# A change to a kernel

A Trainium2 kernel in raw Bass. Each change is traced through the code before it is run; then its result is given, and at the end why.

## The inputs

From the reference program:

~~~python
D_MODEL = 1024
BATCH = 1
SEQ = 256
DEPTH = 2
CHUNK = 64
N_META = 16
Q_BLOCK = 128
PAD = Q_BLOCK - N_META
N_A_LAYERS = DEPTH // 2
N_B_LAYERS = DEPTH - N_A_LAYERS
RMS_EPS = 1e-6
GN_EPS = 1e-5
ROPE_THETA = 10000.0
MASK_VALUE = -1e30
RET_HEADS = 4
RET_QK_DIM = D_MODEL // RET_HEADS
RET_V_DIM = 2 * D_MODEL // RET_HEADS
RET_IN = 2 * RET_HEADS * RET_QK_DIM + 2 * RET_HEADS * RET_V_DIM
MLA_HEADS = 8
MLA_NOPE = 128
MLA_ROPE = 64
MLA_V = 128
MLA_Q_RANK = 768
MLA_KV_RANK = 512
FFN_HIDDEN = ((8 * D_MODEL + 3 * 256 - 1) // (3 * 256)) * 256
DEPTH_2 = 1
H_A = 8
HD_A = 64
W_A = H_A * HD_A
MOBA_BLOCK = 256
MOBA_TOPK = 3
Q_CHUNK = 64
NUM_BUCKETS = 32
MAX_EXACT = NUM_BUCKETS // 2
MAX_DISTANCE = 128
H_B = 4
HD_B = 128
W_B = H_B * HD_B
CONV_K = 4
DN_CHUNK = 64
N_GROUPS = 4
EXPERTS_PER_GROUP = 8
TOPK_IN_GROUP = 2
D_FF_EXPERT = 256
D_IN = 3 * W_A + 4 * W_B + 2 * H_B + 2 * D_MODEL
N_MOD = 6
EPS = 1e-6
NEG = -1e30
_drawn_inputs = setup_inputs
def setup_inputs(seed=0):
    out = dict(first_inputs(seed))
    for name, value in second_inputs(seed + 1).items():
        if name != "x":
            out[name + "_2"] = value
    return out
def setup_inputs(seed=0):
    import zlib
    import numpy as np
    out = dict(_drawn_inputs(seed))
    spreads = {}
    factors = {'norm_mix_g': 3.749,
     'norm_ffn_g': 4.391,
     'ret_gn_g': 8.0,
     'mla_norm_kv_g': 8.0,
     'mla_kv_a_norm_g': 8.0,
     'mla_q_a_norm_g': 8.0,
     'rel_bias_2': 3.152,
     'final_norm_w_2': 7.78,
     'norm1_w_2': 8.0,
     'norm2_w_2': 4.781,
     'b_mod_2': 3.458,
     'onorm_w_2': 8.0,
     'b_rg_2': 8.0,
     'b_re_2': 23.304}
    for name, (base, spread) in spreads.items():
        noise = np.random.default_rng([zlib.crc32(name.encode()), seed]).standard_normal(out[name].shape)
        drawn = base * np.exp(spread * noise) if base else spread * noise
        out[name] = jnp.asarray(drawn.astype(out[name].dtype))
    for name, factor in factors.items():
        out[name] = (out[name] * factor).astype(out[name].dtype)
    return out
~~~

## The kernel

This version passes the check below. Parts that the changes do not touch are left out, as marked.

~~~python
import numpy as np
import concourse.bass as bass
from concourse import mybir
from concourse.alu_op_type import AluOpType as ALU
from contextlib import ExitStack
F32 = mybir.dt.float32
F32R = mybir.dt.float32r
I32 = mybir.dt.int32
ACT = mybir.ActivationFunctionType
AX = mybir.AxisListType
D = 1024
KD = 8
NMETA = 16
# ... lines 14 to 24 left out
def dense_plan():
    plan = []
    def serial(mat, ks, ms):
        for m in ms:
# ... lines 29 to 43 left out
    for layer in range(2):
# ... lines 45 to 56 left out
        w13 = [(f"w{a}_{layer}", m) for m in range(KH) for a in (1, 3)]
# ... lines 58 to 70 left out
    for up in ("up_b", "up_a"):
        outer(4, [(up, m) for m in range(4)])
        serial(up, 4, range(4, 8))
# ... lines 74 to 150 left out
        self.queue, self.sems, self.n = queue, sems, [0] * len(sems)
    def load(self, slot, out, in_, *after):
        self.n[slot] += 16
        sem, n = self.sems[slot], self.n[slot]
        self.queue.silent(lambda e: e.dma_start(out, in_).then_inc(sem, 16), *after)
        self.busy[0] = max(self.busy[0], self.queue.clock + 1.0) + width(out) * out.shape[0] * 4 / 360e3
        WHEN[sem.name, n] = self.busy[0] + 1.5
        return sem, n
# ... lines 159 to 162 left out
class Program:
    def __init__(self, nc, ctx, io):
# ... lines 165 to 169 left out
        self.bank_free = [[] for _ in range(8)]
# ... lines 171 to 187 left out
    def now(self):
        return [(q.sem, q.count) for q in (self.pe, self.act, self.dve, self.pool)]
# ... lines 190 to 242 left out
    def step(self, lane):
        gens = self.lanes[lane]
        got = next(gens[0][0], "end")
# ... lines 246 to 258 left out
    def polls(self):
        for _ in range(STEPS[self.phase]):
# ... lines 261 to 266 left out
    def need(self, given, *lanes):
        while not given():
            self.force(*lanes)
    def drain(self, *but):
        while any(v for k, v in self.lanes.items() if k not in but):
            self.force(*(k for k in self.lanes if k not in but))
    def until(self, *toks):
        t = when(list(toks))
        while self.pe.clock + 0.3 < t and self.poll(t - 0.2):
            pass
# ... lines 277 to 365 left out
    def wanted(self, x, k):
        while x[k] is None:
# ... lines 368 to 462 left out
def layer0(p):
# ... lines 464 to 466 left out
    for n, size in (("q1", NT), ("q2", NT), ("k1", NT), ("k2", NT)):
        pair = []
        for i in range(2):
            t, at = p.place(f"{n}_{i}", [size], at)
# ... lines 471 to 477 left out
    on, at = p.place("on", [3, 512], at)
# ... lines 479 to 510 left out
    xs = []
    for k in range(KD):
        norm.fast(h[:, k, :], (p.sq, sq), hin[k])
        xs.append((x[0][:, k, :], x[1][:, k, :],
# ... lines 515 to 637 left out
    for hd in range(4):
# ... lines 639 to 642 left out
        if hd == 0:
            p.groups([0, 1, 2, 3], NT, xs, [take] * 4)
            p.need(lambda: "C" in box0, "norm")
        for b in range(4):
            if hd:
                p.group(b, NT, xs, take)
# ... lines 649 to 655 left out
        for m in range(4):
# ... lines 657 to 660 left out
            p.group(m, NT, xs, evac_v)
        p.need(lambda: past["z"] >= hd, "attention")
        for m in range(4):
# ... lines 664 to 668 left out
            p.group(m, NT, xs, evac_g)
        box_g = box["g"]
    xs, norm = residual(p, zs, NT, 0, [(p.xa, "norm_ffn0", 0)])
    p.drain("lo")
    return xs[0], norm
def residual(p, x, n, c0, nexts):
    norm = Norm(p, p.acc, p.sq, n, D, 1e-6)
    xs = [Parts(KD, "lo") for _ in nexts]
    def evac(m, b, tok):
# ... lines 678 to 681 left out
        for i, ((hi, lo), g, skip) in enumerate(nexts):
            gm = p.g(g)[:, m:m + 1]
            hk, lk = hi[:, m, 0:n - skip], lo[:, m, 0:n - skip]
            p.cut(xs[i], m, hk, lk, hm[:, skip:n], t, g=gm)
# ... lines 686 to 688 left out
    return xs, norm
def ffn(p, xs, norm, n, c0, nexts, at):
# ... lines 691 to 719 left out
    p.groups([0, 1, 2, 3], n, xs, [lambda b, tok, i=i: evac(i // 2, i % 2, b, tok) for i in range(4)])
# ... lines 721 to 723 left out
    for i in range(4, 2 * KH):
        p.group(b, n, xs, lambda b, tok: evac(i // 2, i % 2, b, tok))
        b = (b + 1) % 6
    if nexts is None:
# ... lines 728 to 732 left out
        xs, xd, na, nb = final_residual(p, ts)
        p.need(lambda: xs[0], "lo")
        xs[0] = (xs[0][0], xs[0][1], [xs[0][2], sh])
        return xs, xd, na, nb
# ... lines 737 to 741 left out
def layer1(p, xq, xkv, norm):
# ... lines 743 to 759 left out
    ex, at = p.place("ex", [2, 416], at)
    mx, at = p.place("mx", [2, 8], at)
    pt1, at = p.place("pt1", [2, 384], at)
    pt0, _ = p.place("pt0", [2, NX], p.acc2_at)
# ... lines 764 to 870 left out
    def attend(h):
# ... lines 872 to 888 left out
        for i, (o, n) in enumerate(((0, 144), (144, 272))):
            te.append(p.a(ex[:, i2, o:o + n], sm[:, i2, o:o + n], ACT.Exp, t, ptf[i2], scale=SC,
# ... lines 891 to 894 left out
        for i, (o, n) in enumerate(((0, 144), (144, 272))):
            tn.append(p.ts(dve, ex[:, i2, o:o + n], ex[:, i2, o:o + n], mx[:, i2, 6 + i:7 + i], None, ALU.mult,
                           None, t))
        yield tn
        p.tr(bank[6][:, 0:128], ex[:, i2, 16:144], p.ident, tn[0], free[6])
        p.tr(bank[7][0:16, 0:128], ex[:, i2, 0:16], p.ident, free[7])
        p.tr(bank[6][:, 128:256], ex[:, i2, 160:288], p.ident, tn[1])
        p.tr(bank[6][:, 256:384], ex[:, i2, 288:416], p.ident)
        t = p.tr(bank[7][0:16, 128:256], ex[:, i2, 144:160], p.ident, last=True)
# ... lines 904 to 941 left out
    xs, norm = residual(p, os_, NX, NMETA, [(p.xa, "norm_ffn1", 0)])
    p.drain("lo")
    return xs[0], norm
class Modulation:
# ... lines 946 to 955 left out
    def load(self, i):
        if i < self.limit and i not in self.inn:
            r, k = divmod(i, 8)
            c = r % 2 * (CW // 2)
            self.inn[i] = self.ring.load(i % 4, self.bufs[i % 4][:, :], self.p.io["wm"][r // 2 * 8 + k][:, c:c + CW // 2],
                                         self.free.get(i - 4), self.p.scratch_free)
# ... lines 962 to 967 left out
    def slabs(self):
        p = self.p
        bank = p.bank[7]
        while self.step < self.limit:
# ... lines 972 to 1006 left out
                    p.mod_done[r // 2] = t
                    self.turned = r + 1
MOD0, MODP = 32, 0
LATE = 3.0
MOBA = 0.0
DLT = 0.0
def bias_table(p, at):
    rb, at = p.place("rb", [8 + 768], at)
    row, at = p.place("brow", [384], at)
    s = Ring(p.sp, [p.sem("s_rb"), p.sem("s_rb2"), p.sem("s_skew")])
    t1 = s.load(0, rb[0:32, 0:8], p.io["relb"])
    t2 = s.load(1, rb[0:32, 8:776], p.io["onehot"])
    yield [t1, t2]
    t = p.mm(p.bank[7][0:8, 0:384], rb[0:32, 0:8], rb[0:32, 8:392], True, True, t1, t2, p.bank_free[7], last=True)
    t = p.stt(p.dve, row[0:8, :], p.bank[7][0:8, 0:384], 8.0, rb[0:8, 392:776], ALU.mult, ALU.add, t)
    p.bank_free[7] = [t]
    skew = p.io["skew"]
    src = row[0:8, :].unsqueeze(1).to_broadcast([8, 128, 384])
    p.skewed = s.load(2, bass.AP(tensor=skew.tensor, offset=0, ap=[[128 * 385, 8], [385, 128], [1, 384]]), src, t)
    p.outs.append(p.skewed)
def final_residual(p, ts):
    n = NX
    na, nb = Norm(p, p.acc, p.sq, n, D, 1e-6), Norm(p, p.acc2, p.sq2, n, D, 1e-6)
    xs, xd = Parts(KD, "lo"), [None] * KD
    hi, lo = p.xd
    def evac(m, b, tok):
        hm = p.h[:, m, NMETA:NT]
        t = p.tt(p.dve, hm, p.bank[b][:, 0:n], hm, ALU.add, tok)
        p.bank_free[b] = [t]
        na.add(hm, t, p.acc_free)
        read = na.read
        def then(u):
            xs[m] = (hi[:, m, :], lo[:, m, :], u)
            t = p.ts(p.dve, hm, hm, p.g("final_g")[:, m:m + 1], None, ALU.mult, None, u, read)
            nb.add(hm, t, p.acc_free)
            xd[m] = t
        p.cut(xs, m, hi[:, m, 0:n], lo[:, m, 0:n], hm, t, p.fab_done, g=p.fa[:, m:m + 1], then=then)
    p.groups([0, 1, 2, 3], n, ts, [lambda b, tok, m=m: evac(m, b, tok) for m in range(4)])
    for m in range(4, 8):
        p.group(m % 4, n, ts, lambda b, tok: evac(m, b, tok))
    return xs, xd, na, nb
def modulation_columns(p):
    m = p.modc
    hi, lo = p.xd
    t = p.ts(p.dve, p.fa[:, :], m[:, 8:16], 1.0, None, ALU.add, None, *p.mod_done)
    t = p.tt(p.dve, p.a1[:, :], p.fa[:, :], p.g("norm1"), ALU.mult, t)
    u = p.tt(p.dve, p.fa[:, :], p.a1[:, :], p.g("final_g"), ALU.mult, t)
    t = p.ts(p.dve, p.a2[:, :], m[:, 32:40], 1.0, None, ALU.add, None)
    t = p.tt(p.dve, p.a2[:, :], p.a2[:, :], p.g("norm2"), ALU.mult, t)
    v = p.ts(p.dve, p.g1h[:, :], m[:, 16:24], 0.5, None, ALU.mult, None)
    p.fab_done = [t, u, v]
    def shift(*after):
        two = m[:, 0:8].unsqueeze(2).to_broadcast([128, 8, 2])
# ... lines 1060 to 1066 stand in the diff
    for n in ("vb", "kbg", "kd", "PTd", "N", "T", "Tt"):
        bufs[n], at = p.place(n, [2, 4, 128], at)
    kq_at = at
    kq, at = p.place("kq", [8, NX], at)
    vf_at = at
    vf, at = p.place("vf", [4, NX], at)
    c0 = at
    pad, at = p.place("pad", [8, 260], at)
    rr, at = p.place("rr", [2 * NX], at)
    sd, at = p.place("convt", [4, NX], at)
    Bm, ct = p.place("Bm", [2, 4, 128], c0)
    Y, ct = p.place("Y", [2, 4, 128], ct)
    DD, ct = p.place("DD", [512], ct)
    masks, ct = p.place("masks", [1024], ct)
    assert ct <= at
    eg_at = at
    eg, at = p.place("eg", [2, 512], at)
    qa, at = p.place("qa", [4, NX], at)
    ka, at = p.place("ka", [4, NX], at)
    zs, at = p.place("zs", [4, NX], at)
    tk, at = p.place("tk", [24, 8], at)
    mx, at = p.place("mxa", [2, 8], at)
    end_at = at
    cst, at = p.place("cst3", [256], at)
    ss, at = p.place("ss", [2, NX], at)
    vat, _ = p.place("vat", [2, 512], p.acc2_at)
    sm, ct = p.place("sma", [2, 384], vf_at)
    bias = [p.place("bias0", [NX], ct)[0]]
    pt, ct = p.place("pta", [2, 384], kq_at)
    bias.append(p.place("bias1", [NX], ct)[0])
    ct = p.acc_at
    for i in range(2):
        b_, ct = p.place(f"bias{2 + i}", [NX], ct)
        bias.append(b_)
    yah, _ = p.place("yah", [4, NX], eg_at, F32R)
    yal, _ = p.place("yal", [4, NX], end_at, F32R)
    oT, _ = p.place("oT", [4, NX], s0)
    oss, _ = p.place("oss", [2, 2, NX], s0 + 4096)
    ybh, _ = p.place("ybh", [4, NX], s0 + 12288, F32R)
    ybl, _ = p.place("ybl", [4, NX], s0 + 8192, F32R)
    bas, _ = p.place("bas", [NX], p.xa_at + 16 * NX * 4)
    gates, _ = p.place("gates", [16, NX], p.xa_at)
    h1h, bt = p.place("h1h", [8, NX], p.xb_at, F32R)
    h1l, bt = p.place("h1l", [8, NX], bt, F32R)
    wba, bt = p.place("wba", [64], bt)
    wbah, bt = p.place("wbah", [64], bt, F32R)
    wbal, bt = p.place("wbal", [64], bt, F32R)
    start = p.scratch_free
    ring = Ring(p.sp, [p.sem(f"s_b2{i}") for i in range(2)])
    cin = ring.load(0, cst[:, :], io["cst3"][:, 0:256], start)
    win = ring.load(1, wba[:, :], io["wba"], start)
    mat = lambda name: (cst if C3OFF[name] < 256 else masks)[:, (C3OFF[name] + (0 if C3OFF[name] < 256 else -256)):][
        :, 0:128]
    box = {}
    R, Rp = rr[:, 0:NX], rr[:, NX:2 * NX]
    def factors():
        yield lambda: [na.last, nb.last] if nb.k == KD else None
        o = bank[7]
        for i, acc in enumerate((p.acc2, p.acc2, p.acc, p.acc)):
            d = p.mm(o[:, i:i + 1], acc[:, 128 * (i % 2):128 * (i % 2) + 128], p.ones[:, 0:1], True, True, na.last,
                     nb.last, free[7] if i == 0 else None, last=i == 3)
# ... lines 1128 to 1193 left out
    p.groups([0, 1, 2, 3], NX + 2, xs, [lambda b, tok, i=i: evac_conv(0, i, b, tok, True) for i in range(4)])
    h1 = Parts(KD, "h10", "h11", "h12", "h13")
    tmp, _ = p.place("h1tmp", [4, NX], s0)
    def materialise(k):
        i = k % 4
        yield lambda: [box["RR"], xd[k]] if "RR" in box and xd[k] else None
        after = [xd[k], box.get(("sf", i)), start, box["RR"]]
# ... lines 1201 to 1219 left out
    for i in range(4):
        p.group((4, 5, 0, 1)[i], NX + 2, xs, lambda b, tok: evac_conv(2, i, b, tok, True))
# ... lines 1222 to 1229 left out
        p.mm(out, wbah[:, 8 * k:8 * k + 8], hi, k == 0, False, tok, tw, free[0])
        p.mm(out, wbah[:, 8 * k:8 * k + 8], lo, False, False)
        x = p.mm(out, wbal[:, 8 * k:8 * k + 8], hi, False, k == 7, last=k == 7)
    x = p.a(bas[0:8, :], out, ACT.Copy, x)
    free[0] = [x]
    box["ba"] = x
    p.group(1, NX, h1, lambda b, tok: evac_conv(1, 2, b, tok))
    p.group(2, NX, h1, lambda b, tok: evac_conv(1, 3, b, tok))
    p.xx = [p.tt(pool, p.h[:, k, NMETA:NT], p.h[:, k, NMETA:NT], R, ALU.mult, xd[k], box["x", k], box["R"])
            for k in range(KD)]
    p.xx_done = p.xx[-1]
    n = [3]
    def tile(x, done):
        p.group(n[0] % 4, NX, x, done)
        n[0] += 1
    def evac_z(i, b, tok):
        z = p.a(zs[:, i, :], bank[b][:, 0:NX], ACT.Tanh, tok, start, scale=0.5)
        t["z", i] = p.stt(dve, zs[:, i, :], zs[:, i, :], 1.0, bank[b][:, 0:NX], ALU.add, ALU.mult, z)
        free[b] = [t["z", i]]
    gt, dn = {}, {}
    def evac_gate(i, b, tok):
        gt[i] = p.a(gates[:, i, :], bank[b][:, 0:NX], ACT.Tanh, tok, scale=0.5)
        free[b] = [gt[i]]
    p.phase = 6
    p.later = {"moba0": MOBA, "moba1": MOBA, "d0": DLT, "d1": DLT, "scan": DLT}
    ya = Parts(4, "moba0", "moba1")
    biases = Ring(p.sp, [p.sem(f"s_bias{i}") for i in range(4)])
    for e in range(2):
        p.spawn(f"moba{e}", moba(p, e, d, qa, ka, vat, bias, biases, sm, mx, pt, yah, yal, ya, dn))
    def evac_qk(key, dst, b, tok):
        dn[key] = free[b] = p.a(dst, bank[b][:, 0:NX], ACT.Copy, tok, start)
        free[b] = [dn[key]]
    def evac_va(i, b, tok):
        dn["v", i] = p.a(vat[:, i, :], bank[b][:, :], ACT.Copy, tok, p.acc_free, box["R"], start)
        free[b] = [dn["v", i]]
    evacs = {"z": evac_z, "g": evac_gate, "q": lambda i, b, tok: evac_qk(("q", i), qa[:, i, :], b, tok),
             "k": lambda i, b, tok: evac_qk(("k", i), ka[:, i, :], b, tok)}
    for j, c in enumerate(ORDER):
        if c == "v":
            p.wide([n[0] % 4, (n[0] + 1) % 4], h1, evac_va)
            n[0] += 2
        else:
            i = ORDER[:j].count(c)
            tile(h1, lambda b, tok: evacs[c](i, b, tok))
    mh, bt = p.place("mh", [8, NX], p.xb_at, F32R)
    ml, bt = p.place("ml", [8, NX], bt, F32R)
    half, ms = {}, Parts(8, "ms")
    def evac_b(i, b, tok):
        g = gates[:, 8 + i, :]
        half[i] = p.stt(dve, g, g, 1.0, bank[b][:, 0:NX], ALU.add, ALU.mult, tok, gt[8 + i])
        free[b] = [half[i]]
    def evac_a(i, b, tok):
        g = gates[:, i, :]
        x = p.stt(dve, g, g, 1.0, bank[b][:, 0:NX], ALU.add, ALU.mult, tok, gt[i])
# ... lines 1284 to 1289 stand in the diff
        yield x
        x = p.tt(dve, ml[:, i, :], gates[:, i, :], mh[:, i, :].bitcast(F32), ALU.subtract, x)
        ms[i] = (mh[:, i, :], ml[:, i, :], x)
    for ups, evac in ((d.yb, evac_b), (ya, evac_a)):
        p.groups([0, 1, 2, 3], NX, ups, [lambda b, tok, i=i, evac=evac: evac(i, b, tok) for i in range(4)])
        for i in range(4, 8):
            p.group(i % 4, NX, ups, lambda b, tok, evac=evac: evac(i, b, tok))
    p.drain("ms")
    p.acc_free = p.now()
    return ms
def moba(p, e, d, qa, ka, vat, bias, biases, sm, mx, pt, yah, yal, ya, dn):
    dve, bank, free = p.dve, p.bank, p.bank_free
    b, r = 4 + e, slice(64 * e, 64 * e + 64)
    spans = ((0, 128), (128, 256))
    tr = pv = None
    yield lambda: d.room()
    room = d.room()
    got = {}
    def load(hp, *after):
        if hp < 4:
            i = 2 * (hp % 2) + e
            src = bass.AP(tensor=p.io["skew"].tensor, offset=127 + (2 * hp + e) * 128 * 385, ap=[[384, 128], [1, 256]])
            got[hp] = biases.load(i, bias[i][:, :], src, p.skewed, *after)
    load(0, room, p.acc_free)
    load(1, room, p.acc_free)
    for hp in range(4):
        h = 2 * hp + e
        yield lambda: [dn["q", hp], dn["k", hp], got[hp]] if ("k", hp) in dn else None
        p.mm(bank[b][:, 0:128], qa[r, hp, 0:128], ka[r, hp, 0:128], True, True, dn["q", hp], dn["k", hp], free[b])
        t = p.mm(bank[b][:, 128:384], qa[r, hp, 128:256], ka[r, hp, :], True, True, last=True)
        tm = []
        for i, (o, n) in enumerate(spans):
            tm.append(dve.do(lambda g, o=o, n=n, i=i, bh=bias[2 * (hp % 2) + e]: g.tensor_tensor_reduce(
                out=sm[:, e, o:o + n], in0=bank[b][:, o:o + n], in1=bh[:, 256 - n:256], scale=1.0,
                scalar=-3e38, op0=ALU.add, op1=ALU.max, accum_out=mx[:, e, i:i + 1]), t, got[hp], tr, room,
                p.scratch_free))
        free[b] = [tm[1]]
        load(hp + 2, tm[1])
        t = p.ts(dve, mx[:, e, 2:4], mx[:, e, 0:2], -0.125, None, ALU.mult, None, *tm)
        tx = []
        for i, (o, n) in enumerate(spans):
            tx.append(p.a(sm[:, e, o:o + n], sm[:, e, o:o + n], ACT.Exp, t, scale=0.125,
                          bias=mx[:, e, 2 + i:3 + i], accum=mx[:, e, 4 + i:5 + i]))
        yield tx
        t = dve.do(lambda g: g.reciprocal(mx[:, e, 6:8], mx[:, e, 4:6]), *tx)
        te = []
        for i, (o, n) in enumerate(spans):
            te.append(p.ts(dve, sm[:, e, o:o + n], sm[:, e, o:o + n], mx[:, e, 6 + i:7 + i], None, ALU.mult,
                           None, t))
        yield te
        p.tr(bank[b][:, 0:128], sm[:, e, 0:128], p.ident, te[0], free[b])
        p.tr(bank[b][:, 128:256], sm[:, e, 128:256], p.ident, te[1])
        tr = p.tr(bank[b][:, 256:384], sm[:, e, 256:384], p.ident, last=True)
# ... lines 1343 to 1360 left out
class Delta:
# ... lines 1362 to 1486 left out
    def matrices(self, i):
# ... lines 1488 to 1495 left out
        if "conv_done" not in m:
            m["conv_done"] = p.now()
# ... lines 1498 to 1605 left out
                    x = p.mm(bank[5][:, 128 * h:128 * h + 128], m["kd"][r, i, h, :], new[r, i, h, :], True, True, v,
                             t["kd", i], free[5] if h == 0 else None, last=h == 3)
                if n:
                    s_in = p.tt(dve, S2, S2, four(bank[5][:, :]), ALU.add, x, pre)
                else:
                    s_in = p.cp(dve, S2, four(bank[5][:, :]), x, ready)
                free[5] = [s_in]
            for h in range(4):
                b = 6 + h // 2
                o = bank[b][:, 256 * (h % 2) + 64 * n:256 * (h % 2) + 64 * n + 64]
                if n:
                    p.mm(o, S[:, h, :], kq[:, 4 + h, c], True, False, t["qg", i])
                y = p.mm(o, new[r, i, h, :], PT[r, i, h, r], n == 0, True, v, t["PT", i], t["qg", i],
                         free[b] if n == 0 and h % 2 == 0 else None, last=h == 3)
        self.scanned = [v, y]
        for i in range(2):
            p.spawn(f"d{i}", self.output(i))
    def output(self, pr):
        p, m, t = self.p, self.m, self.t
        dve, pool, bank, free = p.dve, p.pool, p.bank, p.bank_free
        oT, oq = m["oT"], m["kq"]
        b, b4 = 6 + pr, 4 + pr
        yield self.scanned
        s2 = m["oss"][:, pr, :, :]
        s = p.a(s2, bank[b][:, :].rearrange("p (h n) -> p h n", h=2), ACT.Square, self.scanned)
        yield s
        col, x = self.lengths(b4, s2, [s], 4.0 / 128, 4e-6)
        yield x
        x = self.spread(b4, col, x)
        y = p.a(oq[:, 4 + 2 * pr:6 + 2 * pr, :], bank[b4][:, :].rearrange("p (h n) -> p h n", h=2), ACT.Copy, x)
        free[b4] = [y]
        for e in range(2):
            h = 2 * pr + e
            d = p.stt(dve, oT[:, h, :], bank[b][:, 256 * e:256 * e + 256], p.g("onorm"), oq[:, 4 + h, :], ALU.mult,
                      ALU.mult, y)
            d2 = p.tt(pool, oT[:, h, :], oT[:, h, :], m["zs"][:, h, :], ALU.mult, d, t["z", h])
            d2 = p.split(m["ybh"][:, h, :], m["ybl"][:, h, :], oT[:, h, :], d2)
            self.yb[h] = (m["ybh"][:, h, :], m["ybl"][:, h, :], d2)
        free[b] = [d]
def router_in(p):
    p.wr, _ = p.place("wr6", [288], p.rv_at)
    p.c6, _ = p.place("c6", [200], p.xa_at + 16384)
    def load(after):
        ring = Ring(p.sp, [p.sem("s_wr"), p.sem("s_c6")])
        p.wr_in = ring.load(0, p.wr[:, :], p.io["wr"], after)
        p.c_in = ring.load(1, p.c6[:, :], p.io["cst6"], after)
    p.router_in = load
class Experts:
    def __init__(self, p):
        self.p = p
    def memory(self):
        p = self.p
        F, A = p.scratch, SB0
# ... lines 1659 to 1669 stand in the diff
        for i in range(2):
            t, at = p.place(f"we{8 + i}", [CW], at)
            slots.append((t, "up"))
        at = p.xb_at
        for i in range(2):
            t, at = p.place(f"we{10 + i}", [CW], at)
            slots.append((t, "out"))
        self.hi, A = p.place("tokhi", [2, 1024], A, F32R)
        self.lo, A = p.place("toklo", [2, 1024], A, F32R)
        self.XT, A = p.place("XT", [KD, 256], A)
        self.S, A = p.place("S6", [2, 2, 256], A, F32R)
        self.SW, end = p.place("SW6", [2, 2, 128], p.acc2_at)
        self.C, end = p.place("C6", [2, NX], end, F32R)
        assert end <= p.rv_at
        self.a_, A = p.place("a6", [2, 256], A)
        self.sg, A = p.place("sg6", [2, 256], A)
        self.aT, A = p.place("aT6", [2, 256], A)
        self.xs, _ = p.place("xs6", [1024], A)
        self.yg, _ = p.place("yg6", [1024], A)
        self.yh, A = p.place("yh6", [1024], A, F32R)
        self.yl, A = p.place("yl6", [1024], A, F32R)
        self.g2r, A = p.place("g2r", [1024], A)
        while A + CW * 4 <= p.xa_at:
            t, A = p.place(f"we{len(slots)}", [CW], A)
            slots.append((t, "out"))
        self.x3, at = p.place("x3", [2, 1024], SB0)
        self.fw, at = p.place("fw", [1024], at)
        self.ys, at = p.place("ys6", [2, 1024], at)
        self.slots = slots
        self.ring = Ring(p.sp, [p.sem(f"s_we{i}") for i in range(len(slots))])
        self.inn, self.used = {}, {}
        self.next = 0
    def load(self, kinds, *after):
        n = len(self.slots)
        if self.next >= 96:
            return False
        s = self.next % n
        if self.slots[s][1] not in kinds:
            return False
        p, i = self.p, self.next
        self.inn[i] = self.ring.load(s, self.slots[s][0][:, :], p.io["we"][i],
                                     self.used[i - n] if i >= n else None, *after)
        self.next += 1
        return True
    def project(self, ms):
        p = self.p
        io, dve, pool, bank, free = p.io, p.dve, p.pool, p.bank, p.bank_free
        up = p.now()
        self.up = up
# ... lines 1719 to 1727 stand in the diff
        def column(k, xt, x):
            for t in range(2):
                a = p.tr(bank[4 + t][:, 128 * (k % 4):128 * (k % 4) + 128], p.h[:, k, NMETA + 128 * t:
                         NMETA + 128 * t + 128], p.ident, xt, free[4 + t] if k % 4 == 0 else None, last=k % 4 == 3)
                if k % 4 == 3:
                    c = p.a(self.x2tok[:, t, 512 * (k // 4):512 * (k // 4) + 512], bank[4 + t][:, :], ACT.Copy, a,
                            *up)
                    free[4 + t] = [c]
                    self.tok = c
            for t in range(2):
                tr[k % 4] = p.mm(bank[6 + t][:, 0:36], self.xr[:, k % 4, 128 * t:128 * t + 128],
                                 wr[:, 36 * k:36 * k + 36], k == 0, k == 7, x, wr_in,
                                 free[6 + t] if k == 0 else None, last=t == 1)
        todo = []
        def evac(m, b, tok):
            hm = p.h[:, m, NMETA:NT]
            t = p.stt(dve, hm, bank[b][:, 0:NX], p.g1h[:, m:m + 1], hm, ALU.mult, ALU.add, tok, p.xx[m])
            free[b] = [t]
            norm.add(hm, t, p.acc_free)
            x = p.ts(dve, self.xr[:, m % 4, :], hm, p.a2[:, m:m + 1], None, ALU.mult, None, t, tr.get(m % 4), *up)
            todo.append((m, t, x))
        for k in range(KD):
            x = p.mm(bank[7][:, 0:36], p.modc[:, 24 + k:25 + k].to_broadcast([128, 128]), wr[:, 36 * k:36 * k + 36],
                     k == 0, k == 7, wr_in, free[7] if k == 0 else None, last=k == 7)
        self.cb = p.tt(dve, v("cb"), bank[7][:, 0:36], p.g("b_r"), ALU.add, x, *up)
        free[7] = [self.cb]
        p.groups([0, 1, 2, 3], NX, ms, [lambda b, tok, m=m: evac(m, b, tok) for m in range(4)])
        gone = p.now()
        for _ in range(2):
            self.load(("up",), *gone)
        for m in range(4, 8):
            while len(todo) > 3:
                column(*todo.pop(0))
            p.group(m % 4, NX, ms, lambda b, tok: evac(m, b, tok))
            while len(todo) > 1:
                column(*todo.pop(0))
        while todo:
            column(*todo.pop(0))
        self.logit = tr[3]
        self.norm = norm
        while self.load(("up", "out"), *p.now()[:3], norm.last):
            if self.next >= len(self.slots):
                break
    def route(self):
        p, v = self.p, self.v
        dve, pool, bank, free = p.dve, p.pool, p.bank, p.bank_free
        L = self.rt
        off = R6OFF
        s2 = lambda name, n: v(name).rearrange("p (t n) -> p t n", t=2)
        red = lambda out, x, op, *after: dve.do(lambda e: e.tensor_reduce(out, x, AX.X, op), *after)
        for t in range(2):
            a = p.mm(bank[4][:, t:t + 1], p.acc[:, 128 * t:128 * t + 128], p.ones[:, 0:1], True, True,
                     self.norm.last, free[4] if t == 0 else None, last=t == 1)
# ... lines 1781 to 1785 left out
        x1 = p.a(self.xs[:, :], self.x2tok[:, 1, :], ACT.Copy, scale=r[1])
        h1 = p.a(self.hi[:, 1, :], self.xs[:, :], ACT.Copy, x1)
        l1 = p.tt(pool, self.lo[:, 1, :], self.xs[:, :], self.hi[:, 1, :].bitcast(F32), ALU.subtract, h1)
# ... lines 1789 to 1795 left out
        def first(oh, x, mx, n, a):
            io_ = self.c6[:, 64:64 + n].unsqueeze(1).to_broadcast([128, 2, n])
            tmp = L[:, off["tmp"]:off["tmp"] + 2 * n].rearrange("p (t n) -> p t n", t=2)
            a = p.tt(dve, tmp, x, bc(mx, n), ALU.is_equal, a)
            a = p.stt(dve, tmp, tmp, -100.0, io_, ALU.mult, ALU.add, a, self.c_in)
# ... lines 1801 to 1820 left out
        st = self.c6[:, 72:200]
# ... lines 1822 to 1850 left out
    def run(self):
        p, v = self.p, self.v
        dve, pool, bank, free = p.dve, p.pool, p.bank, p.bank_free
        out_done = p.now()
        iota = self.c6[:, 0:64].unsqueeze(1).to_broadcast([128, 4, 64])
# ... lines 1856 to 1874 left out
                    for j in (k - 1, k):
                        o = bank[b][:, 256 * (j % 2):256 * (j % 2) + 256]
                        if j % 2:
                            y = p.ts(dve, self.XT[:, j, :], o, p.a2[:, j:j + 1], p.modc[:, 24 + j:25 + j],
                                     ALU.mult, ALU.add, x, y, reader.get("XT"))
                        else:
                            y = p.a(self.XT[:, j, :], o, ACT.Identity, x, reader.get("XT"),
                                    scale=p.a2[:, j:j + 1], bias=p.modc[:, 24 + j:25 + j])
                        xt[q, j] = y
                    free[b] = [y]
            reader["S", i] = x
        def weigh(pr):
            q, i = pr // 2, pr % 2
            for t in range(2):
                w = v("W")[:, 32 * t + 2 * pr:32 * t + 2 * pr + 2].unsqueeze(2).to_broadcast([128, 2, 64])
                s = self.S[:, q % 2, t, 128 * i:128 * i + 128].bitcast(F32).rearrange("p (e s) -> p e s", e=2)
                a = p.tt(dve, self.SW[:, i, t, :].rearrange("p (e s) -> p e s", e=2), s, w, ALU.mult, sel[q],
                         self.W, reader.get(("SW", i)))
            reader["Sw", q % 2] = a
            sw[pr] = a
        def gains():
            for k in range(KD):
                b = self.turn() if k % 4 == 0 else b
                x = p.mm(bank[b][:, 128 * (k % 4):128 * (k % 4) + 128],
                         p.modc[:, 40 + k:41 + k].to_broadcast([128, 128]), p.ident, True, True,
                         free[b] if k % 4 == 0 else None, last=k % 4 == 3)
                if k % 4 == 3:
                    self.g2 = p.a(self.g2r[:, 512 * (k // 4):512 * (k // 4) + 512], bank[b][:, :], ACT.Copy, x)
                    free[b] = [self.g2]
        def turned(pr):
            i = pr % 2
            b = self.turn()
            for t in range(2):
                x = p.tr(bank[b][:, 128 * t:128 * t + 128], self.SW[:, i, t, :], p.ident, sw[pr],
                         free[b] if t == 0 else None, last=t == 1)
            reader["SW", i] = x
            a = p.a(self.sg[:, i, :], bank[b][:, 0:256], ACT.Copy, x, adone.get(("a", pr - 2)),
                    accum=v("wcol")[:, i:i + 1])
            c = p.ts(dve, self.C[:, i, :], bank[b][:, 0:256], 0.0, None, ALU.is_gt, None, a, reader.get(("C", i)))
            free[b] = [c]
            wc[pr] = (a, c)
        self.order, self.at = (4, 5, 6, 7), 0
        ydone, adone = {}, {}
        def up(pr):
            q, i = pr // 2, pr % 2
            b = self.turn()
            for k in range(KD):
                c = 6 * pr + k // 2
                buf = self.slots[c % len(self.slots)][0]
                for e in range(2):
                    last = e == 1 and (k % 2 == 1)
                    x = p.mm(bank[b][64 * e:64 * e + 64, :], self.XT[:, k, 128 * i + 64 * e:128 * i + 64 * e + 64],
                             buf[:, 1024 * (k % 2) + 512 * e:1024 * (k % 2) + 512 * e + 512], k == 0, k == 7,
# ... lines 1928 to 1934 stand in the diff
            s = p.a(self.sg[:, i, :], bank[b][:, 0:256], ACT.Silu, x, wc[pr][0])
            a = p.stt(dve, self.a_[:, i, :], bank[b][:, 256:512], v("wcol")[:, i:i + 1], self.sg[:, i, :], ALU.mult,
                      ALU.mult, s, wc[pr][0], reader.get(("a", i)))
            free[b] = [a]
            adone[pr] = adone["a", pr] = a
        def turn_a(pr):
            i = pr % 2
            b = self.turn()
            for f in range(2):
                x = p.tr(bank[b][:, 128 * f:128 * f + 128], self.a_[:, i, 128 * f:128 * f + 128], p.ident,
                         adone[pr], free[b] if f == 0 else None, last=f == 1)
            reader["a", i] = x
            y = p.a(self.aT[:, i, :], bank[b][:, 0:256], ACT.Copy, x, reader.get(("aT", i)))
            free[b] = [y]
            adone[pr] = y
        def down(pr):
            i = pr % 2
            bs = [self.turn(), self.turn()]
            for half in range(2):
                for f in range(2):
                    c = 6 * pr + 4 + f
                    buf = self.slots[c % len(self.slots)][0]
                    for e in range(2):
                        x = p.mm(bank[bs[half]][64 * e:64 * e + 64, :],
                                 self.aT[:, i, 128 * f + 64 * e:128 * f + 64 * e + 64],
                                 buf[:, 1024 * e + 512 * half:1024 * e + 512 * half + 512], f == 0, f == 1,
# ... lines 1961 to 1967 stand in the diff
                             reader["y", 1], self.g2)
                    free[bs[half]] = [h]
                    ydone[pr, half] = h
                    continue
                h = p.a(self.yh[:, s], bank[bs[half]][:, :], ACT.Copy, x, reader.get(("y", half)))
                l = p.tt(dve, self.yl[:, s], bank[bs[half]][:, :], self.yh[:, s].bitcast(F32), ALU.subtract, h)
                free[bs[half]] = [l]
                ydone[pr, half] = l
            reader["aT", i] = x
        def scatter(pr, halves=(0, 1)):
            i = pr % 2
            for half in halves:
                for t in range(2):
                    o = bank[2 * t + half][:, :]
                    c = self.C[:, i, 128 * t:128 * t + 128]
                    s = slice(512 * half, 512 * half + 512)
                    p.mm(o, c, self.yh[:, s], pr == 0, False, ydone[pr, half], wc[pr][1],
                         free[2 * t + half] if pr == 0 else None)
                    x = p.mm(o, c, self.yl[:, s], False, pr == 14, last=True)
                reader["y", half] = x
            reader["C", i] = x
            self.scattered = x
        def partial():
            for half in range(2):
                for t in range(2):
                    s = slice(512 * half, 512 * half + 512)
                    b = 2 * t + half
                    a = p.tt(dve, self.x3[:, t, s], bank[b][:, :], self.g2r[:, s], ALU.mult, self.scattered, self.g2)
                    free[b] = [a]
                    self.parts = p.tt(pool, self.x3[:, t, s], self.x3[:, t, s], self.x2tok[:, t, s], ALU.add, a)
        select(0)
        self.weights()
        gather(0, range(8))
        weigh(0)
        for pr in range(16):
            q = pr // 2
            if pr == 2:
                self.ask()
            up(pr)
            if pr % 2 == 0 and q < 7:
                select(q + 1)
            if pr < 15:
                weigh(pr + 1)
            if pr:
                scatter(pr - 1, [0])
                turn_a(pr)
                scatter(pr - 1, [1])
            else:
                gains()
                turn_a(pr)
            if pr == 15:
                partial()
                self.fw_in = Ring(p.sp, [p.sem("s_fwr")]).load(0, self.fw[:, :], bass.AP(
# ... lines 2021 to 2035 left out
    def rest(self):
# ... lines 2037 to 2039 left out
        ends = p.now()
# ... lines 2041 to 2052 left out
    def dense(self, ends, loads):
        p, v = self.p, self.v
        dve, pool, bank, free = p.dve, p.pool, p.bank, p.bank_free
        w = [s[0] for s in self.slots]
        h2, xs, wq = w[6], w[7], v("L")[:, 0:64]
        a = p.stt(dve, wq, v("pos"), 64.0, v("W"), ALU.is_ge, ALU.mult, *ends)
        for t in range(2):
            x = p.a(xs[:, 1024 * t:1024 * t + 1024], self.x2tok[:, t, :], ACT.Copy, *ends, scale=v("r4")[:, t:t + 1])
        for k in range(KD):
            for t in range(2):
                y = p.tr(bank[4][:, 128 * t:128 * t + 128], xs[:, 1024 * t + 128 * k:1024 * t + 128 * k + 128],
# ... lines 2064 to 2136 left out
def program(nc, io, dump=None):
    with ExitStack() as ctx:
# ... lines 2139 to 2147 left out
                pairs[-1].append(t)
        p.xa, p.xb = pairs
        p.xd, dt = [], p.xa_at
        for part in ("hi", "lo"):
            t, dt = p.place("xd" + part, [KD, NX + 2], dt, F32R)
            p.xd.append(t)
        p.vec, at = p.place("vec", [NV], at)
        cst, at = p.place("cst", [260], at)
        small, at = p.place("small", [88], at)
        p.cact, p.modc, p.fa = small[:, 0:8], small[:, 8:56], small[:, 56:64]
        p.a1, p.a2, p.g1h = small[:, 64:72], small[:, 72:80], small[:, 80:88]
        p.acc2_at = at
        p.acc2, at = p.place("acc2", [NX], at)
        p.sq2, at = p.place("sq2", [NX], at)
        p.R2, at = p.place("Rp", [NX], at)
        p.R, at = p.place("R", [NT], at)
        p.rv_at = at
        at += 288 * 4
        p.col, at = p.place("col", [48], at)
        p.col_at = 0
        p.acc_at = at
        p.acc, at = p.place("acc", [NT], at)
        p.sq, at = p.place("sq", [NT], at)
        p.ident, p.ones, p.sel4 = cst[:, 0:128], cst[:, 128:256], cst[:, 256:260]
        p.scratch = at
        p.acc_free = None
        p.mod_done = [None] * 3
        p.g = lambda name: p.vec[:, VOFF[name]:VOFF[name] + dict(VEC)[name]]
        s_in = Ring(p.sp, [p.sem(f"s_in{i}") for i in range(5)])
        p.vec_in = s_in.load(0, p.vec[:, :], io["vec"])
        piece = lambda i, a, b: [s_in.load(i, p.h[:, a:b, :], io["h0"][:, a:b, :])] * (b - a)
        p.h_in = piece(1, 0, 2)
        p.raw_halves(0)
        p.h_in += piece(2, 2, 4) + piece(3, 4, 8)
        p.raw_halves(1)
        p.cst_in = s_in.load(4, cst[:, :], io["cst"][:, 0:260])
        p.layer = 0
        xs, norm = layer0(p)
        p.scratch_free = p.now()
        p.phase = 1
        p.spawn("mod", bias_table(p, p.xb_at))
        p.mod = Modulation(p, SB1 // 32 * 32 - 2 * CW * 4 - 2048)
        p.mod.start(0)
        xs, norm = ffn(p, xs, norm, NT, 0, [(p.xa, "norm_mix1", NMETA), (p.xb, "norm_kv", 0)], p.scratch)
        p.scratch_free = p.now()
        p.layer = 1
        p.phase = 2
        xs, norm = layer1(p, xs[0], xs[1], norm)
        p.scratch_free = p.now()
        p.phase = 3
        p.mod.limit = 48
        p.mod.start(MOD0)
        xs, xd, na, nb = ffn(p, xs, norm, NX, NMETA, None, p.scratch)
# ... lines 2201 to 2209 stand in the diff
        p.sp.wait(*p.outs)
        block = ctx.enter_context(nc.Block())
        @block.sync
        def _(e):
            p.sp.run(e)
        @block.tensor
        def _(e):
            p.pe.run(e)
        @block.scalar
        def _(e):
            p.act.run(e)
        @block.vector
        def _(e):
            p.dve.run(e)
        @block.gpsimd
        def _(e):
            p.pool.run(e)
def rope_tables(dim):
    pos = np.arange(NT, dtype=np.float32)
    inv = (np.float32(1.0) / (np.float32(10000.0) ** (np.arange(0, dim, 2, dtype=np.float32) / np.float32(dim)))).astype(np.float32)
    ang = pos[:, None] * inv[None, :]
    return np.cos(ang).T.astype(np.float32), np.sin(ang).T.astype(np.float32)
def constants():
    c = np.zeros((128, NC), np.float32)
    c[:, COFF["ident"]:COFF["ident"] + 128] = np.eye(128)
    c[:, COFF["ones"]:COFF["ones"] + 128] = 1.0
    for q in range(4):
        c[32 * q, COFF["sel4"] + q] = 1.0
    cos, sin = rope_tables(256)
    c[:, COFF["cos_r"]:COFF["cos_r"] + NT] = cos
    c[:, COFF["sin_r"]:COFF["sin_r"] + NT] = sin
    k = np.arange(128)
    c[k, COFF["perm"] + (k ^ 32)] = 1.0
    cos, sin = rope_tables(64)
    c[:, COFF["cos_m"]:COFF["cos_m"] + NT] = cos[k % 32]
    c[:, COFF["sin_m"]:COFF["sin_m"] + NT] = sin[k % 32] * np.where(k % 64 < 32, -1, 1)[:, None]
    m = COFF["mask"]
    c[0:64, m + 80:m + 144] = -1e30
    c[0:64, m + 144 + 208:m + 144 + 272] = -1e30
    return c
def decay():
    out = np.zeros((4, 128, NDEC), np.float32)
    slot = np.arange(NT) + 112
    chunk = slot // 64
    for h in range(4):
        log_g = np.log1p(-np.float32(2.0) ** np.float32(-5 - h)).astype(np.float64)
        d = np.exp(log_g * np.abs(slot[None, :] - slot[:, None])) * (chunk[:, None] <= chunk[None, :]) / 16
        for j, (a, b) in enumerate(TILES):
            i0 = (0, 16, 144)[j]
            out[h, :b - a, DEC[j]:DEC[j] + NT - i0] = d[a:b, i0:]
    return out
def constants3():
    c = np.zeros((128, NC3), np.float32)
# ... lines 2263 to 2304 left out
def layout(i):
# ... lines 2306 to 2316 left out
    for a in range(2):
        for n in "123":
            mats[f"w{n}_{a}"] = i["ffn_w" + n][a]
# ... lines 2320 to 2333 left out
    return {
# ... lines 2335 to 2338 left out
        "wr": np.ascontiguousarray(router.reshape(8, 128, 36).transpose(1, 0, 2)).reshape(128, 288),
# ... lines 2340 to 2355 left out
~~~

## The check

Each version is built for the chip and then run in the instruction-level simulator with its race detector on. The run must end, and the outputs must be finite and agree with the reference within bounds. A version can fail by a data race, a semaphore race, a deadlock, NaN or inf, wrong values, a read of memory that it has not written, or a refusal by the build. The simulator fills memory that was never written with NaN and refuses most reads of bytes that still belong to an earlier tile.

## Change 1, to the kernel above

~~~diff
--- before.py
+++ after.py
@@ -1060,7 +1060,7 @@
         w = p.a(hi[:, :, NX:NX + 2], two, ACT.Copy, *p.mod_done, *after)
         return p.tt(p.dve, lo[:, :, NX:NX + 2], two, hi[:, :, NX:NX + 2].bitcast(F32), ALU.subtract, w)
     p.shift = shift
-def block2(p, xs, xd, na, nb):
+def block2(p, xs, xd, na, nb, ex):
     io, dve, pool, bank, free = p.io, p.dve, p.pool, p.bank, p.bank_free
     s0 = at = p.scratch
     bufs = {}
@@ -1284,6 +1284,10 @@
         free[b] = [x]
         x = p.tt(pool, g, g, gates[:, 8 + i, :], ALU.add, x, half[i])
         p.spawn("ms", cut(i, x))
+        if i == 0:
+            gone = p.now()
+            while ex.load(("early",), *gone):
+                pass
     def cut(i, x):
         yield x
         x = p.a(mh[:, i, :], gates[:, i, :], ACT.Copy, x)
@@ -1659,11 +1663,11 @@
         slots = []
         for i in range(8):
             t, F = p.place(f"we{i}", [CW], F)
-            slots.append((t, "up"))
+            slots.append((t, "early" if i < 6 else "up"))
         self.x2tok, F = p.place("x2tok", [2, 1024], F)
         self.rt, F = p.place("rt6", [RTW], F)
         self.xr, _ = p.place("xr6", [4, NX], p.acc2_at)
-        self.wr, self.c6, self.wr_in, self.c_in = p.wr, p.c6, p.wr_in, p.c_in
+        self.wr, self.c6 = p.wr, p.c6
         self.iflag, F = p.place("iflag", [8], F, mybir.dt.int32)
         assert F <= SB1, F
         at = p.xa_at
@@ -1719,9 +1723,9 @@
         L, off = self.rt, R6OFF
         self.v = lambda name: L[:, off[name]:off[name] + R6[name]]
         v = self.v
-        wr_in = self.wr_in
-        for _ in range(8):
-            self.load(("up",), *up)
+        wr_in, self.c_in = p.wr_in, p.c_in
+        while self.next < 8:
+            self.load(("early", "up"), *up)
         norm = Norm(p, p.acc, p.sq, NX, D, 1e-6)
         tr = {}
         wr = self.wr
@@ -1928,7 +1932,7 @@
                              xt[q, k], self.inn[c], free[b] if k == 0 else None, last=last)
                 if k % 2:
                     self.used[c] = x
-                    self.load(("up", "out"))
+                    self.load(("early", "up", "out"))
             reader["XT"] = x
             if pr == 0:
                 turned(0)
@@ -1961,7 +1965,7 @@
                                  adone[pr], self.inn[c], free[bs[half]] if f == 0 else None, last=e == 1)
                     if half == 1:
                         self.used[c] = x
-                        self.load(("up", "out"))
+                        self.load(("early", "up", "out"))
                 s = slice(512 * half, 512 * half + 512)
                 if pr == 15:
                     h = p.tt(dve, self.yg[:, s], bank[bs[half]][:, :], self.g2r[:, s], ALU.mult, x, reader["y", 0],
@@ -2201,9 +2205,9 @@
         p.scratch_free = p.now()
         router_in(p)
         p.phase = 4
-        ms = block2(p, xs, xd, na, nb)
         ex = Experts(p)
         ex.memory()
+        ms = block2(p, xs, xd, na, nb, ex)
         ex.project(ms)
         ex.route()
         ex.run()
~~~

### Trace

1. The diff, hunk by hunk.
- `block2` gains a parameter `ex`.
- `evac_a` gains, for `i == 0`, `gone = p.now()` and a loop of `ex.load(("early",), *gone)`. This puts DMAs from `io["we"]` into expert slots, on the semaphores `s_we{i}`.
- `memory` tags slots 0 to 5 `"early"` and no longer copies `wr_in` and `c_in`.
- `project` reads `p.wr_in, p.c_in` and loads until `self.next` is 8, with kinds `("early", "up")`.
- The refills in `up` and `down` accept `"early"` as well.
- `program` builds `Experts` and calls `memory()` before `block2`.

2. Names and call order. `memory()` now runs before `block2`. It uses `p.scratch`, `p.xa_at`, `p.xb_at`, `p.acc2_at`, `p.rv_at`, `p.wr` and `p.c6`. The first five are set in `program`, and the last two by `router_in(p)`, which still runs earlier.

`p.wr_in` and `p.c_in` are set only inside the closure stored as `p.router_in`. Its call is in lines left out. The old `memory()` read both names right after `block2`, so the call has happened by the end of `block2`. `project` runs after that and sets `self.c_in` before `route` and its `first` use it. No name is read too early.

Inside `block2`, does `ex` or `gone` collide with something? The printed lines give neither name another meaning there.

3. Placement order. Expert tiles are now placed over bytes that `block2` places afterwards and then uses. Does the later placement take ownership? In `block2`, `sma` is placed at `vf_at` and `pta` at `kq_at` before `vf` and `kq` are used, and `yah` is placed over `eg` before `eg` is used. `place` therefore only names an address. Names, sizes and semaphore totals are unchanged, so no space sum changes.

4. The load loop by hand. `ex.load` with `next` = 0: s = 0, kind `"early"`, loaded, returns True. The trips 1 to 5 do the same. At 6 the kind is `"up"`, not in `("early",)`, so it returns False and the loop ends with `next` = 6. `i >= n` is false throughout, so `used` is not indexed.

In `project`, `while self.next < 8` loads 6 and 7, both `"up"`, and ends; it cannot spin. Then `range(2)` loads 8 and 9 (`"up"`). The final `while` takes the `"out"` slots and breaks at `self.next >= len(self.slots)`, before slot 0 comes up as `"early"`. The refills begin at i = n, s = 0, and their kinds include `"early"`. Both printed refill sites were changed, so no slot stays empty for lack of a kind.

5. Which bytes do the early slots cover? `up` indexes a slot up to 1024 + 512 + 512 = 2048 elements, and the modulation (48 columns of 128 in three rounds) agrees with CW = 2048. A slot is 8192 bytes per partition, and six cover s0 to s0 + 49152.

The block's layout from s0:
- `vb` to `Tt`, seven of 4096 bytes: 0 to 28672.
- `kq`: 28672 to 36864.
- `vf`: 36864 to 40960.
- `pad`: 40960 to 49280.
- `rr` to 51328, `convt` to 55424.
- `eg` from 55424, `qa`, `ka`, `zs` to 71808, then `tk`, `mxa` and `end_at`.

Overlays inside the early range are `oT`, `oss`, `ybl` (8192 to 12288), `ybh` (12288 to 16384), `h1tmp`, `sma`, `bias0`, `pta`, `bias1`, `Bm` and `Y`. `yah` is at 55424, above 49152, and `yal` is at `end_at`, also above.

6. Question: does anything still to be issued after `evac_a(0)` read or write 0 to 49152? The rest of the `up_a` groups read `ya`, that is `yah` and `yal`, outside the range. `evac_a` and `cut` touch `gates` (at `xa_at`), `mh` and `ml` (at `xb_at`) and PSUM. `half` is the gates again. Slots 6 and 7 would have covered `yah`, and they are still loaded in `project` after `up = p.now()`. No remaining reader shows in the printed lines.

7. Question: are the earlier readers covered by `gone`? The loop `for ups, evac in ((d.yb, evac_b), (ya, evac_a))` issues all eight `up_b` groups first, so every matmul on `ybh`/`ybl` has been issued before the first `ya` group. `evac_a(0)` is called with the token of its bank's finished group, which needs all four `ya` parts. Hence both `moba` lanes have issued their last transposes and products, the readers of `sma` and `pta`. `output` has issued its use of `kq` and `oT`, since `d.yb` is filled from there.

`p.now()` returns `(q.sem, q.count)` for PE, ACT, DVE and Pool. A matmul without `last` does not raise its own count, but the Trainium skill's TensorE page states that matmuls start and complete in program order, so the later `last` matmul covers it. Completion is what is waited for, since the counts come from the instructions themselves.

The end of `moba` (1343 to 1360) is left out; what is visible is that the `ya` parts depend on it.

8. DMAs into the range. `p.now()` does not list SP. The bias loads write `bias0` and `bias1` inside the range. Each `got[hp]` is waited for by the DVE `tensor_tensor_reduce` of the same hp, for hp 0 to 3, and `load(hp + 2)` does nothing for hp 2 and 3. Those DVE instructions lie within the DVE count in `gone`, so the bias writes precede the expert writes. `cst3` and `wba` are placed elsewhere. No DMA in the printed lines reads the range.

9. Writers between the early load and the experts' reads. `project` writes `x2tok`, which starts after eight slots at s0 + 65536, then `rt`, and `xr` at `acc2`. `route` writes buffers in `SB0` and `rt`. `dense` uses slots 6 and 7 only after `ends`. The weights in slots 0 to 5 stay intact, and `up` and `down` wait on `self.inn[c]` before reading them.

10. Does the SP queue block? The six DMAs wait there on `gone`, and any later load on that queue waits behind them. Every instruction counted in `gone` was emitted before, and its own waits name tokens that existed then, so it cannot depend on a later DMA. No cycle follows. `self.busy[0]` and the SP clock only shift the estimates that choose polling, while the tokens carry the order.

11. Semaphores. Each slot has its own `s_we{i}`, with one DMA to 16 in flight. The refill waits on `used[i - n]`, a matmul that itself waited for the first 16. The Trainium skill's DMA page asks for one semaphore per in-flight slot, and that holds here.

12. Weighing. The riskiest access is the early DMA over `ybh`/`ybl`, `sma` and the bias tiles. It is closed by `gone = p.now()` taken after the `up_b` groups and the complete first `up_a` group, and by the limit of six slots, 49152 < 55424. What remains open is only the tail of the lanes in unprinted lines. A pass is the forecast.

Verdict before the run: it passes the check (chance of passing: 88 in 100).

### Result

The version passed the check.

## Why change 1 passed

A near version failed with a data race:

~~~text
RaceCondition: Single-core race (core 0)
WRITE(we7_153) without proper synchronization with prior op READ(yah_215) which is PE instruction #7474, but this WRITE is only synchronized with PE instructions through #7432. The current op is SDMA packets on HWDGE queue of SP (qSPDynamicHW) engines 0,1,2,3,4,5,6,7,8,9,10,11,12,13,14,15 (#229 on engine 0).
Prior Instruction I-9110 :  PE Matmult out=[dt.float32@bank3_set:[[512, 128], [1, 256]]] in=[dt.float32r@yah_215_set+256:[[1024, 128], [1, 256]], dt.float32r@wlo0_56_set+1664:[[2048, 128], [1, 128]]] start_tensor_calc=False stop_tensor_calc=False tile_size=(128, 128) tile_position=(0, 0) 
[cut]
~~~

From that version to this one:

~~~diff
--- before.py
+++ after.py
@@ -1664,6 +1664,5 @@
         for i in range(8):
             t, F = p.place(f"we{i}", [CW], F)
-            slots.append((t, "early"))
-        slots = slots[0:6] + [slots[7], (slots[6][0], "up")]
+            slots.append((t, "early" if i < 6 else "up"))
         self.x2tok, F = p.place("x2tok", [2, 1024], F)
         self.rt, F = p.place("rt6", [RTW], F)
~~~

The easiest place to break is the reach of the early loads over `yah`, which the remaining `up_a` groups still read after `evac_a(0)` takes `gone = p.now()`. From the printed shapes, counted from `p.scratch`, `eg` and so `yah` start at byte 55424, and `yah` has four rows of 1024 bytes, ending at 59520. A slot is 8192 bytes, so six early slots end at 49152. `slots.append((t, "early" if i < 6 else "up"))` therefore keeps `we6` and `we7` out of the loop `while ex.load(("early",), *gone)`; they are first loaded in `project`, after a later `p.now()`.

The near version tagged all eight early, then put `slots[7]` at index 6 and relabelled `we6` as `"up"`. Its loop thus also loaded `we7`, bytes 57344 to 65536. The message names `WRITE(we7_153)` against `READ(yah_215)`, PE #7474, while the write was ordered only through #7432. That read starts at `yah` element 256, row 1, bytes 56448 to 57472, and its last 128 bytes lie in `we7`.

The deciding rule, that a write must be ordered after a prior read of the same bytes, comes from the message. The byte overlap comes from the code.

The trace in hindsight. The forecast was right. Steps 5 and 6 decided it: 49152 lies below 55424, and step 6 says that slots 6 and 7 "would have covered `yah`", the pair the near version's message then names for `we7`. Recounted, the numbers hold. 

Step 2's order of `p.router_in`, step 7's end of `moba` and step 9's account of `route` rested partly on left-out lines, and step 3's reading of `place` was inferred. The pass settles these in the simulator for this schedule; nothing was run on a chip.

To carry over. When a prefetch into aliased scratch is moved earlier behind a snapshot such as `p.now()`, add up in bytes where its buffers end, and compare that with every tile that instructions issued after the snapshot still read.
